# A change to a kernel

A Trainium2 kernel in raw Bass. Each change is traced through the code before it is run; then its result is given, and at the end why.

## The inputs

From the reference program:

~~~python
D_MODEL = 1024
BATCH = 1
SEQ = 1024
DEPTH = 1
CHUNK = 64
POOL_WINDOWS = (2, 4, 8, 16)
POOL_GROUP = 64
D_POOL = POOL_GROUP * len(POOL_WINDOWS)
N_HEADS = 8
HEAD_DIM = 64
D_ATTN = N_HEADS * HEAD_DIM
N_PREV_CHUNKS = 8
BAND = (N_PREV_CHUNKS + 1) * CHUNK
REL_CLIP = 128
N_REL = 2 * REL_CLIP + 1
D_CONV = 256
CONV_WIDTH = 31
D_FF = 4 * D_MODEL
N_BRANCH = 3
IN_SIZES = (D_POOL, D_ATTN, D_ATTN, D_ATTN, 2 * D_CONV, N_BRANCH * D_MODEL)
IN_SPLITS = tuple(int(v) for v in np.cumsum(IN_SIZES)[:-1])
D_IN = int(sum(IN_SIZES))
ALPHA = (2.0 * DEPTH) ** 0.25
BETA = (8.0 * DEPTH) ** -0.25
LN_EPS = 1e-5
NEG_INF = -1e30
kernel_name = "hybrid_chunk_causal_pool_attn_conv_block"
_drawn_inputs = setup_inputs
def setup_inputs(seed: int = 0) -> dict:
    key = jax.random.key(seed)
    ks = jax.random.split(key, 26)
    L, D = DEPTH, D_MODEL
    def nrm(k, shape, scale):
        return jax.random.normal(k, shape, jnp.float32) * scale
    return {
        'x': nrm(ks[0], (BATCH, SEQ, D), 1.0),
        'c': nrm(ks[1], (BATCH, D), 1.0),
        'w_ada': nrm(ks[2], (L, D, 6 * D), 0.5 * D ** -0.5),
        'b_ada': nrm(ks[3], (L, 6 * D), 0.02),
        'w_in': nrm(ks[4], (L, D, D_IN), D ** -0.5),
        'b_gate': nrm(ks[5], (L, N_BRANCH * D), 0.1),
        'w_pool': nrm(ks[6], (L, len(POOL_WINDOWS), POOL_GROUP, POOL_GROUP), POOL_GROUP ** -0.5),
        'pool_scale': 1.0 + nrm(ks[7], (L, D_POOL), 0.1),
        'rel_bias': nrm(ks[8], (L, N_HEADS, N_REL), 0.1),
        'conv_w': nrm(ks[9], (L, CONV_WIDTH, D_CONV), CONV_WIDTH ** -0.5),
        'conv_b': nrm(ks[10], (L, D_CONV), 0.02),
        'conv_ln_g': 1.0 + nrm(ks[11], (L, D_CONV), 0.05),
        'conv_ln_b': nrm(ks[12], (L, D_CONV), 0.02),
        'w_br_pool': nrm(ks[13], (L, D_POOL, D), BETA * D_POOL ** -0.5),
        'w_br_attn': nrm(ks[14], (L, D_ATTN, D), BETA * D_ATTN ** -0.5),
        'w_br_conv': nrm(ks[15], (L, D_CONV, D), BETA * D_CONV ** -0.5),
        'w_o': nrm(ks[16], (L, D, D), BETA * D ** -0.5),
        'ln_mix_g': 1.0 + nrm(ks[17], (L, D), 0.05),
        'ln_mix_b': nrm(ks[18], (L, D), 0.02),
        'w_ff1': nrm(ks[19], (L, D, D_FF), D ** -0.5),
        'b_ff1': nrm(ks[20], (L, D_FF), 0.02),
        'w_ff2': nrm(ks[21], (L, D_FF, D), BETA * D_FF ** -0.5),
        'b_ff2': nrm(ks[22], (L, D), 0.02),
        'ln_ff_g': 1.0 + nrm(ks[23], (L, D), 0.05),
        'ln_ff_b': nrm(ks[24], (L, D), 0.02),
    }
def setup_inputs(seed=0):
    import zlib
    import numpy as np
    out = dict(_drawn_inputs(seed))
    spreads = {}
    factors = {'b_ada': 3.627,
     'b_gate': 8.0,
     'pool_scale': 8.0,
     'rel_bias': 31.624,
     'conv_b': 8.0,
     'conv_ln_g': 34.385,
     'conv_ln_b': 64.0,
     'w_br_attn': 3.407,
     'ln_mix_b': 2.924,
     'b_ff1': 8.0,
     'b_ff2': 8.0,
     'ln_ff_b': 2.849}
    for name, (base, spread) in spreads.items():
        noise = np.random.default_rng([zlib.crc32(name.encode()), seed]).standard_normal(out[name].shape)
        drawn = base * np.exp(spread * noise) if base else spread * noise
        out[name] = __import__('jax').numpy.asarray(drawn.astype(out[name].dtype))
    for name, factor in factors.items():
        out[name] = (out[name] * factor).astype(out[name].dtype)
    return out
~~~

## The kernel

This version passes the check below. Parts that the changes do not touch are left out, as marked.

~~~python
import concourse.bass as bass
from concourse import mybir
from contextlib import ExitStack
SEQ = 1024
D = 1024
P = 128
KT = D // P
ST = SEQ // P
HALF = 512
D_POOL, D_ATTN, D_CONV = 256, 512, 256
CHUNK, N_PREV = 64, 8
HEADS, HEAD_DIM = 8, 64
PAIRS = HEADS // 2
# ... lines 14 to 28 left out
R_CONVB, R_CLNG, R_CLNB, R_PSC = 104, 106, 108, 110
ROWS_A, ROWS_C = 112, 2 * TAPS
N_P1 = 6
N_GATE0 = N_P1 + 3 * PAIRS
N_FF0 = N_GATE0 + 4 * KT
# ... lines 34 to 43 left out
STEPS = 2 * ST
PROJ = 3 * 2 * KT * 3
PER_STEP = PROJ // STEPS
EARLY = 2
N_SENT = ST - 2
# ... lines 49 to 55 stand in the diff
                w_ff1, b_ff1, w_ff2, b_ff2, ln_ff_g, ln_ff_b, out):
    f32, f32r = mybir.dt.float32, mybir.dt.float32r
    ALU, ACT = mybir.AluOpType, mybir.ActivationFunctionType
    KB = 1024
    base = (nc.sbuf_base + 63) // 64 * 64
    top = nc.sbuf_usable_end
    def at(name, shape, dt, offset):
        size = 4
        for n in shape[1:]:
            size *= n
        assert base + offset + size <= top, (name, base + offset + size - top)
        return nc.alloc_sbuf_tensor_at(name, shape, dt, offset=base + offset)
    act_hi = at("act_hi", [P, KT, SEQ], f32r, 0)
    act_lo = at("act_lo", [P, KT, SEQ], f32r, 32 * KB)
    mid = at("mid", [P, KT, SEQ], f32, 64 * KB)
# ... lines 71 to 73 left out
    X = 120 * KB
# ... lines 75 to 87 left out
    bias_rev = [at(f"bias_rev{i}", [P, BAND], f32, X + 64 * KB + 4 * BAND * i) for i in range(2)]
    probs = [at(f"probs{i}", [P, PADDED], f32, X + 68 * KB + 512 + 2560 * i) for i in range(2)]
    pt_hi = at("pt_hi", [P, BAND_BLOCKS, 2, P], f32r, X + 73 * KB + 512)
    pt_lo = at("pt_lo", [P, BAND_BLOCKS, 2, P], f32r, X + 78 * KB + 512)
    PAD = TAPS - 1
# ... lines 93 to 99 stand in the diff
    conv_sum = conv_sig[0]
    br_hi = at("br_hi", [P, KT, SEQ], f32r, X)
    br_lo = at("br_lo", [P, KT, SEQ], f32r, X + 32 * KB)
    gate_z = [at(f"gate_z{i}", [P, SEQ], f32, X + (92 + 4 * i) * KB) for i in range(2)]
    gate = [at(f"gate{i}", [P, SEQ], f32, X + (72 + 4 * i) * KB) for i in range(3)]
# ... lines 105 to 115 left out
    t1_raw, t4_raw, t3_raw, t2_raw = (at(n, [P, ST // 2, KT // 2, P], f32, X + (48 - 8 * i) * KB)
                                      for i, n in enumerate(("t1_raw", "t4_raw", "t3_raw", "t2_raw")))
# ... lines 118 to 125 left out
    p1_copy, u2, u3, u4 = (at(n, [P, HALF], f32, X + (48 + 2 * i) * KB)
                           for i, n in enumerate(("p1_copy", "u2", "u3", "u4")))
# ... lines 128 to 131 left out
    tw_rows = [at(f"tw_rows{i}", [P, 4, HALF], f32, offset) for i, offset in enumerate((X + 64 * KB, 88 * KB))]
# ... lines 133 to 143 left out
    q1, q2, q4 = (at(n, [P, 4, HALF], f32, X + (40 + 8 * i) * KB) for i, n in enumerate(("q1", "q2", "q4")))
# ... lines 145 to 154 left out
    cols = little("cols", [P, ROWS_A + ROWS_C])
# ... lines 156 to 189 left out
        pair, part = divmod(n - N_P1, 3)
# ... lines 191 to 193 left out
    with ExitStack() as ctx:
        ps = ctx.enter_context(nc.psum_tensor("ps", [P, 8, HALF], f32))
# ... lines 196 to 205 left out
        pool_w_in, rel_in, scratch_stored = sem("pool_w_in"), sem("rel_in"), sem("scratch_stored")
# ... lines 207 to 220 left out
        glu_sig_done, glu_done, zp_done, pooled_done = (
            sem("glu_sig_done"), sem("glu_done"), sem("zp_done"), sem("pooled_done"))
        h_done, half_hi, h_free = sem("h_done"), sem("half_hi"), [sem(f"h_free{i}") for i in range(2)]
        vt_done, vt_hi, vt_free = sem("vt_done"), sem("vt_hi"), sem("vt_free")
        scores_done, biased, exp_done, probs_done = (
            sem("scores_done"), sem("biased"), sem("exp_done"), sem("probs_done"))
        pt_done, pt_hi_done, pt_lo_done = sem("pt_done"), sem("pt_hi_done"), sem("pt_lo_done")
        pv_done, o_copied = sem("pv_done"), sem("o_copied")
        q_zeroed, conv_w_done, gate_in = sem("q_zeroed"), sem("conv_w_done"), sem("gate_in")
        means_summed = sem("means_summed")
        pm_done, pm_scaled, tap_done = sem("pm_done"), sem("pm_scaled"), sem("tap_done")
        csum_done, centred, squared, cvar_read = (
            sem("csum_done"), sem("centred"), sem("squared"), sem("cvar_read"))
# ... lines 234 to 237 left out
        g_done, sig_done, y_done, y_used, merged_step = (
            sem("g_done"), sem("sig_done"), sem("y_done"), sem("y_used"), sem("merged_step"))
# ... lines 240 to 329 left out
        def _(sp):
# ... lines 331 to 335 left out
            def load_ada(i):
                if 3 <= i < 7:
                    sp.wait_ge(reduced, ROW_ORDER.index(i - 3) + 1)
                elif i >= 7:
# ... lines 340 to 347 left out
            def load_x(tiles):
                for i in tiles:
                    sp.dma_start(mid[:, i, :], x_rows[i]).then_inc(x_in[i], 16)
            load_ada(0)
            load_x(range(2))
            for row, n, src in ((R_ADA, 48, b_ada), (R_GATE, 24, b_gate), (R_FF1, 32, b_ff1), (R_CONVB, 2, conv_b),
                                (R_CLNG, 2, conv_ln_g), (R_CLNB, 2, conv_ln_b), (R_PSC, 2, pool_scale)):
# ... lines 355 to 368 left out
            sp.dma_start(rel_dram, rel_ext[:, :]).then_inc(scratch_stored, 16)
# ... lines 370 to 372 left out
            def load_bias(pair):
                if pair >= 2:
                    sp.wait_ge(biased, STEPS * (pair - 1))
# ... lines 376 to 379 left out
            sp.wait_ge(scratch_stored, 16)
            load_bias(0)
            load_bias(1)
            load_block(9)
            for n in range(10, N_GATE0 + 3):
                if n == 12:
# ... lines 386 to 392 stand in the diff
                        sp.dma_start(w_pool_bd[lo:lo + 64, g // 2, lo:lo + 64], w_pool[0, g]).then_inc(pool_w_in, 16)
                if n == N_P1 + 10:
                    load_bias(2)
                if n == N_GATE0 + 1:
# ... lines 397 to 401 left out
            sp.wait_ge(w_lo_done, N_GATE0 + 2)
            load_branches((N_GATE0 + 3) % 2, 0)
            with sp.Fori(2, KT) as j_next:
                j = j_next - 1
                first = [sp.snap(j * P + (C_GATE + b * D)) for b in range(3)]
                cut = [sp.snap(j * 4 + (N_GATE0 + b - 1)) for b in range(4)]
                for b in range(4):
# ... lines 409 to 411 left out
                    slot = (N_GATE0 + b) % 2
# ... lines 413 to 438 left out
            sp.wait_ge(scratch_stored, 48)
            for i, t in enumerate((gate_mix, gate_ff)):
# ... lines 441 to 444 left out
            for i in range(ST):
                sp.wait_ge(mg_lo_done, min(KT + i, 2 * LAST + 1))
                sp.dma_start(mid[:, i, :], x_rows[i]).then_inc(x_in[i], 16)
# ... lines 448 to 474 left out
            def spill(t):
                sp.wait_ge(res_done, t + 1)
                sp.dma_start(resid_rows[t], mid[:, t, :]).then_inc(spilled if t < ST - 1 else spilled_end, 16)
# ... lines 478 to 552 left out
        def _(pool):
# ... lines 554 to 564 left out
            for i, cs in enumerate((slice(BAND, PADDED), slice(0, PADDED - BAND))):
# ... lines 566 to 569 left out
            for g, window in enumerate((2, 4, 8, 16)):
# ... lines 571 to 578 left out
            def window_means(c, totals):
# ... lines 580 to 584 left out
                for rows, total in zip(halves, totals):
                    z = z_pool[rows, c, 0:16]
# ... lines 587 to 594 left out
            a, b = mid[:, 3, :], mid[:, 4, :]
            pool.wait_ge(zp_done, 1)
            z = z_pool[:, 0, :]
# ... lines 598 to 604 left out
            pool.wait_ge(pooled_done, 2)
            z = z_pool[:, 1, :]
            shifted_sum(a, z, 1)
            shifted_sum(b, a, 2)
            shifted_sum(a, b, 4)
# ... lines 610 to 616 stand in the diff
            pool.wait_ge(conv_done, 2)
            pool.wait_ge(br_lo_done, KT)
            pool.wait_ge(y_done, 3)
            def load_rows(p):
                rows = w_ff2[0, 2 * p * P:2 * (p + 1) * P, :].rearrange("(i r) d -> r i d", r=P)
# ... lines 622 to 650 left out
            for t in range(ST + 1):
                if t < ST - 1:
                    pool.wait_ge(mix_scaled, t + 1)
                    nc.gpsimd.tensor_tensor(mid[:, t, :], mix_tmp[t % 2][:, :], ln_b[:, :], ALU.add).then_inc(x1_done, 1)
                    pool.wait_ge(x1_done, t + 1)
                if t >= 1:
                    pool.wait_ge(x1_scaled, t)
                    row = mid[:, t - 1, :]
                    nc.gpsimd.tensor_tensor(row, row, ff2_bias[:, :], ALU.add).then_inc(res_done, 1)
                    pool.wait_ge(res_done, t)
            for p in range(FF_PAIRS):
# ... lines 662 to 664 left out
                elif p == 1:
# ... lines 666 to 668 left out
                for i, (a, b, op) in enumerate(((a21, a22, ALU.add), (h_sum[0][:, :], a11, ALU.subtract),
# ... lines 670 to 681 left out
            for quad, t0, half in ((q1, 0, 0), (q2, 4, 0), (q4, 0, 1), (q4, 4, 1)):
                cs = slice(half * HALF, (half + 1) * HALF)
                if quad is q1:
                    pool.wait_ge(q1_saved, 4)
                else:
                    pool.wait_ge(quad_done, 4 if quad is q2 else 8)
# ... lines 688 to 698 left out
        early_per_step = EARLY * 48 // STEPS
        early_after = {24 * (r + 1) // early_per_step - 1: r for r in range(2 * EARLY)}
        LATE_CUTS = [(pair, r) for pair in range(1, PAIRS) for r in (1, 3, 5)] + [(PAIRS, 1)]
        def half_of(pair, i):
            if pair < PAIRS - 1 and i in half_after:
                return pair + 1, half_after[i]
            if pair == PAIRS - 1 and i in early_after:
                return PAIRS, early_after[i]
# ... lines 707 to 715 stand in the diff
                return nc.scalar.activation(out, in_, ACT.Copy, **kw)
            def cut_hi(n):
                act.wait_ge(w_arrived[n % 2], arrived(n))
                if n >= 2:
                    act.wait_ge(*block_used(n - 2))
                copy(w_hi[n % 2][:, :, :], w_raw[n % 2][:, :, :]).then_inc(w_hi_done, 1)
# ... lines 722 to 724 left out
            def norm(count, t, tile, src=mid):
                act.wait_ge(norm_ready, count + 1)
                nc.scalar.activation(tile, src[:, t, :], ACT.Identity, bias=neg_mean[:, t:t + 1],
                                     scale=rstd[:, t:t + 1]).then_inc(normed, 1)
            act.wait_ge(c_in, 16)
            nc.scalar.activation(c_sig[:, :], c_raw[:, :], ACT.Sigmoid).then_inc(head_sb_done, 1)
            def save_ada_row(i):
                act.wait_ge(head_ps_done, (1, 5, 4, 6)[i])
                copy(ada_row[i], ps[0:1, ADA_BANKS[i], :]).then_inc(head_sb_done, 1)
            for i in range(ST + 1):
                if i < ST:
                    take_root(i, i)
                if 1 <= i < ST:
                    norm(i - 1, i - 1, mid[:, i - 1, :])
                if i == 2:
                    save_ada_row(0)
                elif i == 4:
# ... lines 742 to 744 left out
            for k in range(KT):
# ... lines 746 to 753 left out
                nc.scalar.activation(u_tmp[k % 2][:, :], banks(2 * (k % 2)), ACT.Identity, bias=mod[:, k:k + 1],
                                     scale=mod[:, KT + k:KT + k + 1]).then_inc(u_tmp_done, 1)
            for n in range(N_P1):
# ... lines 757 to 764 left out
                if n >= 4:
                    copy(z_pool[:, n - 4, :], src).then_inc(zp_done, 1)
                cut_hi(n + 2)
            def take_half(pair, r):
                hz = 6 * pair + r
                part, half = divmod(r, 2)
                cs = slice(half * HALF, (half + 1) * HALF)
# ... lines 772 to 778 stand in the diff
                        act.wait_ge(scores_done, STEPS * (pair - 1))
                    elif pair == 0:
                        act.wait_ge(partial_done, 10 - N_DIRECT)
                    else:
                        act.wait_ge(partial_done, 12 - N_DIRECT)
                    for h in range(2):
                        ins = copy(q_block(q_hi[pair % 2], h, half), head_rows(src, h), scale=HEAD_DIM ** -0.5)
                    ins.then_inc(half_hi, 1)
                elif part == 1:
                    if pair == 0:
                        act.wait_ge(partial_done, 11 - N_DIRECT)
                    copy(k_hi[pair % 2][:, cs], src).then_inc(half_hi, 1)
                else:
                    copy(mid[:, 5, cs], src).then_inc(h_free[r % 2], 1)
                if pair == PAIRS and r == 3:
                    act.wait_ge(w_arrived[1], arrived(N_GATE0 + 3))
                    act.wait_ge(*block_used(N_GATE0 + 1))
                    copy(w_hi[1][:, 0:6, :], w_raw[1][:, 0:6, :]).then_inc(w_hi_done, 1)
                elif r in (1, 3, 5):
                    cut_hi(N_P1 + 3 * pair + part + 2)
            def take_v(pair, half):
                act.wait_ge(vt_done, 2 * pair + half + 1)
# ... lines 801 to 803 left out
                else:
                    act.wait_ge(scratch_stored, 16)
                if pair >= 2:
                    act.wait_ge(pv_done, ST * (pair - 1))
                copy(v_hi[pair % 2][:, 4 * half:4 * half + 4, :], ps[:, 3, :].rearrange("p (t d) -> p t d", d=P))\
# ... lines 809 to 813 left out
            def cut_branch_hi(k):
                copy(br_hi[:, k, :], mid[:, k, :]).then_inc(br_hi_done, 1)
            N_STEPS = PAIRS * STEPS
            for a in range(N_STEPS + 2):
                pair, i = divmod(a, STEPS)
                if a < N_STEPS:
                    col, cs = a % (2 * STEPS), prob_cols(i)
                    act.wait_ge(biased, a + 1)
                    nc.scalar.activation(probs[a % 2][:, cs], probs[a % 2][:, cs], ACT.Exp,
                                         bias=neg_max[:, col:col + 1], scale=-1.0,
                                         accum_out=row_sum[:, col:col + 1]).then_inc(exp_done, 1)
                if a >= 3 and a % 2 == 1:
                    tile = (a - 3) // 2
                    act.wait_ge(pv_done, tile + 1)
                    if tile == ST:
                        act.wait_ge(pooled_done, 4)
                    ts = slice(tile % ST * P, (tile % ST + 1) * P)
                    for h in range(2):
                        rows = slice(h * HEAD_DIM, (h + 1) * HEAD_DIM)
                        o = ps[rows, 2, 0:2 * P].rearrange("p (c h q) -> p c h q", h=2, q=CHUNK)[:, :, h, :]
                        copy(mid[rows, 2 + tile // ST, ts].rearrange("p (c q) -> p c q", q=CHUNK), o)\
                            .then_inc(o_copied, 1)
                if 1 <= a <= N_STEPS:
                    b = a - 1
                    nb = blocks_of(b % STEPS // 2)
                    act.wait_ge(pt_done, b + 1)
                    if b >= 2:
                        act.wait_ge(pv_done, b // 2)
                    copy(pt_hi[:, BAND_BLOCKS - nb:, b % 2, :], banks(6)[:, 0:nb * P].rearrange("p (b q) -> p b q", q=P))\
                        .then_inc(pt_hi_done, 1)
# ... lines 844 to 856 stand in the diff
                nc.scalar.activation(gate[b][:, :], src, ACT.Sigmoid,
                                     bias=cols[:, bass.ds(j + (R_GATE + 8 * b), 1)]).then_inc(sig_done, 1)
            def cut_gate_hi(j, b):
# ... lines 860 to 874 stand in the diff
            nc.scalar.activation(conv_std[:, :], conv_std[:, :], ACT.Sqrt).then_inc(cstd_done, 1)
            for b in range(EARLY):
                gate_sigmoid(0, b, gate_z[b][:, :])
            act.wait_ge(y_done, 2)
            cut_gate_hi(0, 3)
            for t in range(2):
                act.wait_ge(cnormed, 2 if t == 1 else 1)
                nc.scalar.activation(conv_sig[t][:, :], mid[:, 6 + t, :], ACT.Sigmoid,
                                     bias=cols[:, R_CLNB + t:R_CLNB + t + 1],
                                     scale=cols[:, R_CLNG + t:R_CLNG + t + 1]).then_inc(conv_sig_done, 1)
            for t in range(2):
                act.wait_ge(conv_done, t + 1)
                cut_branch_hi(6 + t)
            act.wait_ge(g_done, 2)
# ... lines 889 to 891 left out
            act.wait_ge(g_done, 3)
# ... lines 893 to 895 left out
            act.wait_ge(g_done, 4)
# ... lines 897 to 901 left out
            def gate_half_step(j, b):
                act.wait_ge(g_done, j * 3 + (b + 1 - EARLY))
                if b == 0:
                    act.wait_ge(w_lo_done, j * 4 + (N_GATE0 + 2))
                gate_sigmoid(j, b, banks(2 * (b % 2)))
            def cut_hi_into(slot, count):
                act.wait_ge(w_arrived[slot], count)
                copy(w_hi[slot][:, :, :], w_raw[slot][:, :, :]).then_inc(w_hi_done, 1)
# ... lines 910 to 923 left out
            def cut_row_hi(k):
                act.wait_ge(row_in[k % 2], 16 * (k // 2 + 1))
                copy(br_hi[:, k, :], row_raw[k % 2][:, :]).then_inc(row_hi_done, 1)
            def cut_merged_hi(k, cs=slice(0, SEQ)):
                act.wait_ge(merged_step, 3 * (k + 1))
                copy(act_hi[:, k, cs], mid[:, k, cs]).then_inc(mg_hi_done, 1)
            act.wait_ge(y_done, 3 * KT)
            act.wait_ge(tw_summed, 6 * FF_PAIRS)
            copy(tmp[1][:, :], banks(2)).then_inc(y2_saved, 1)
# ... lines 933 to 946 left out
            act.wait_ge(g_done, 3 * KT - EARLY)
# ... lines 948 to 957 left out
            def scale_residual(q):
                copy(mid[:, q, :], mid[:, q, :], scale=ALPHA).then_inc(x1_scaled, 1)
# ... lines 960 to 971 left out
            for t in range(ST - 1):
                if t == 1:
                    act.wait_ge(row_in[0], 16 * (KT // 2 + 1))
                    act.wait_ge(row_lo_done, KT)
                    copy(plain_hi[:, :, :], plain_raw[:, :].rearrange("p (k n) -> p k n", n=P)).then_inc(w_hi_done, 1)
# ... lines 977 to 986 left out
            def cut_set_hi(p):
# ... lines 988 to 999 left out
                copy(set_hi[s][:, 2, :, :], raw_of(p)[:, KT // 2:, P:2 * P]).then_inc(set_hi_done, 1)
            def cut_sums_hi(p):
                act.wait_ge(s_added, 4 * (p - FIRST_PAIR + 1))
                copy(set_hi[p % 2][:, 3:7, :, :], sums_of(p)[:, :, :, :]).then_inc(set_hi_done, 1)
# ... lines 1004 to 1019 left out
            def finish_plain(n):
# ... lines 1021 to 1033 left out
                nc.scalar.activation(row, row, ACT.Square).then_inc(sq_done, 1)
            def cut_t_hi(i, out, raw):
                act.wait_ge(t_added, i)
                copy(out, raw).then_inc(t_hi_done, 1)
            def save_first(p):
# ... lines 1039 to 1043 left out
                copy(p1_copy[:, :], ps[:, prod_bank(p, 0), :]).then_inc(p1_saved, 1)
            def finish_h(p, i):
                row, n = h_buf[p % 2][:, i, :], 2 * p + i
                act.wait_ge(post_done, posts_before(p) + 6 + i)
                nc.scalar.activation(row, row, ACT.Relu,
                                     bias=cols[:, R_FF1 + n:R_FF1 + n + 1]).then_inc(relu_done, 1)
                act.wait_ge(relu_done, n + 1)
                nc.scalar.activation(row, row, ACT.Square).then_inc(sq_done, 1)
            def cut_k_hi(q):
# ... lines 1053 to 1058 left out
                copy(part_hi[s][:, :, :], k_raw[rs][:, :, :]).then_inc(k_hi_done, 1)
# ... lines 1060 to 1088 left out
            for q in range(RAWS, PRODUCTS * FF_PAIRS):
                cut_k_hi(q)
                if q == FF_PAIRS + AHEAD:
                    act.wait_ge(k_used, FF_PAIRS)
                    for t in range(4):
                        copy(q1[:, t, :], ps[:, quad_bank(0, t), :]).then_inc(q1_saved, 1)
# ... lines 1095 to 1103 left out
        def _(dve):
# ... lines 1105 to 1152 left out
            def gate_chunk(i):
                dve.wait_ge(reduced, i + 1)
                dve.wait_ge(ada_bias_in, 32)
                half = slice(i % 2 * HALF, i % 2 * HALF + HALF)
# ... lines 1157 to 1161 left out
            def mixer_columns(h):
# ... lines 1163 to 1168 left out
                scale = mod[:, KT + 4 * h:KT + 4 * h + 4]
                nc.vector.tensor_scalar_add(scale, scale, 1.0).then_inc(mod_done, 1)
            dve.wait_ge(head_ps_done, 3)
            nc.vector.tensor_copy(cols[:, 0:ROWS_A], ps[:, 4, 0:ROWS_A])
            nc.vector.tensor_copy(cols[:, ROWS_A:ROWS_A + ROWS_C], ps[:, 5, 0:ROWS_C]).then_inc(cols_done, 1)
# ... lines 1174 to 1189 left out
            def pool_means(c):
                dve.wait_ge(means_summed, 4 * c + 4)
                for half in range(2):
                    rows = slice(64 * half, 64 * half + 64)
                    z, total = z_pool[rows, c, 16:SEQ], mid[rows, 3 + half, 16:SEQ]
                    nc.vector.scalar_tensor_tensor(out=z, in0=total, scalar=inv_count[rows, c, 15:16], in1=z,
                                                   op0=ALU.mult, op1=ALU.subtract).then_inc(pooled_done, 1)
# ... lines 1197 to 1212 left out
            def take_half_lo(pair, r):
                part, half = divmod(r, 2)
                cs = slice(half * HALF, (half + 1) * HALF)
                src, s = ps[:, r % 2, :], pair % 2
                if part < 2 and pair < PAIRS:
# ... lines 1218 to 1226 left out
                    ins.then_inc(h_free[r % 2], 1)
            def take_v_lo(pair, half):
                dve.wait_ge(vt_hi, 2 * pair + half + 1)
                s, ts = pair % 2, slice(4 * half, 4 * half + 4)
                nc.vector.tensor_tensor(v_lo[s][:, ts, :], ps[:, 3, :].rearrange("p (t d) -> p t d", d=P),
                                        f(v_hi[s][:, ts, :]), ALU.subtract).then_inc(vt_free, 1)
# ... lines 1233 to 1244 left out
            for r in range(6):
# ... lines 1246 to 1259 left out
                elif r == 3:
                    conv_tap(1)
            tap = TAPS_AHEAD
            N_STEPS = PAIRS * STEPS
            for a in range(N_STEPS + 1):
                pair, i = divmod(a, STEPS)
                if a < N_STEPS:
                    col, cs = a % (2 * STEPS), prob_cols(i)
                    dve.wait_ge(scores_done, a + 1)
# ... lines 1269 to 1273 left out
                    nc.vector.tensor_tensor_reduce(out=like_scores(probs[a % 2][:, cs], i), in0=score_cols(i),
                                                   in1=like_scores(bias, i),
                                                   scale=-1.0, scalar=3e38, op0=ALU.add, op1=ALU.min,
                                                   accum_out=neg_max[:, col:col + 1]).then_inc(biased, 1)
                if a >= 1 and half_of(*divmod(a - 1, STEPS)):
                    take_half_lo(*half_of(*divmod(a - 1, STEPS)))
                if late_cut(a):
                    cut_lo_after(*half_of(*divmod(a - 1, STEPS)))
                else:
                    for n in range(2 if a == N_STEPS else 1):
                        conv_tap(tap)
                        tap += 1
                if a < N_STEPS:
# ... lines 1287 to 1290 left out
                if a >= 1:
                    b = a - 1
                    nb = blocks_of(b % STEPS // 2)
# ... lines 1294 to 1298 left out
                if a < N_STEPS and i < 2:
# ... lines 1300 to 1304 left out
            nc.vector.tensor_tensor(conv_sum[:, :], mid[:, 6, :], mid[:, 7, :], ALU.add).then_inc(tap_done, 1)
            def cut_branch_lo(k):
                dve.wait_ge(br_hi_done, k + 1)
                nc.vector.tensor_tensor(br_lo[:, k, :], mid[:, k, :], f(br_hi[:, k, :]), ALU.subtract)\
                    .then_inc(br_lo_done, 1)
            def cut_gate_lo(j, b):
                dve.wait_ge(w_hi_done, j * 4 + (N_GATE0 + b + 3))
                nc.vector.tensor_tensor(w_lo[b % 2][:, :, :], w_raw[b % 2][:, :, :], f(w_hi[b % 2][:, :, :]),
                                        ALU.subtract).then_inc(w_lo_done, 1)
            dve.wait_ge(w_hi_done, N_GATE0 + 4)
# ... lines 1315 to 1330 stand in the diff
            for k in range(3, 6):
                cut_branch_lo(k)
            def gate_product(j, y, bank=None):
                dve.wait_ge(y_done, j * 3 + (y + 1))
# ... lines 1335 to 1337 left out
                elif y == 1 and not (isinstance(j, int) and j == 0):
                    dve.wait_ge(merged_step, j * 3)
                dst = mid[:, bass.ds(j, 1), :].rearrange("p o s -> p (o s)") if y == 0 else tmp[0][:, :]
                nc.vector.tensor_tensor(dst, banks((4, 6, 2)[y] if bank is None else bank), gate[y][:, :], ALU.mult).then_inc(y_used, 1)
            def add_product(j, y, src=None):
                out_tile = mid[:, bass.ds(j, 1), :].rearrange("p o s -> p (o s)")
                dve.wait_ge(y_used, j * 3 + (y + 1))
                if y == 2 and src is not None:
                    dve.wait_ge(merged_step, j * 3 + 1)
                nc.vector.tensor_tensor(out_tile, out_tile, (tmp[0] if src is None else src)[:, :], ALU.add).then_inc(merged_step, y)
# ... lines 1348 to 1352 left out
            dve.wait_ge(csum_done, 2)
# ... lines 1354 to 1357 left out
            cut_gate_lo(0, 3)
            dve.wait_ge(centred, 2)
            dve.wait_ge(squared, 2)
            for t in range(2):
                acc = mid[:, 6 + t, :]
                nc.vector.tensor_tensor(acc, acc, conv_std[:, :], ALU.mult).then_inc(cnormed, 1)
            gate_product(0, 0, 6)
            for t in range(2):
                acc = mid[:, 6 + t, :]
                dve.wait_ge(conv_sig_done, t + 1)
                link(nc.vector.tensor_scalar(acc, acc, cols[:, R_CLNG + t:R_CLNG + t + 1],
                                             cols[:, R_CLNB + t:R_CLNB + t + 1], ALU.mult, ALU.add))
                nc.vector.tensor_tensor(acc, acc, conv_sig[t][:, :], ALU.mult).then_inc(conv_done, 1)
            for t in range(2):
                cut_branch_lo(6 + t)
            gate_product(0, 1, 4)
            cut_gate_lo(1, 0)
# ... lines 1375 to 1377 left out
            cut_gate_lo(1, 1)
            cut_gate_lo(1, 2)
            merge(1)
            cut_gate_lo(1, 3)
# ... lines 1382 to 1670 left out
        def _(pe):
# ... lines 1672 to 1680 left out
            def half_cols(h):
                return slice(h * HALF, (h + 1) * HALF)
# ... lines 1683 to 1739 left out
            for k in range(KT):
# ... lines 1741 to 1743 left out
                for h in range(2):
                    ins = product(ps[:, 4 + h, :], (w_part(0, k), act_part(k, half_cols(h))), k == 0, k == KT - 1)
# ... lines 1746 to 1748 left out
            for n in range(1, N_P1):
# ... lines 1750 to 1752 left out
                elif n == 4:
# ... lines 1754 to 1756 left out
                for h in range(2):
                    for k in range(KT):
                        ins = product(ps[:, 2 * (n % 2) + h, :], (w_part(n, k), act_part(k, half_cols(h))),
# ... lines 1760 to 1764 left out
            def project(pair, m):
                part, r = divmod(m, 48)
                half, kk = divmod(r, 24)
                k, term = divmod(kk, 3)
                n, hz = N_P1 + 3 * pair + part, 2 * part + half
# ... lines 1770 to 1773 left out
                (sh, sl), (mh, ml) = w_part(n, k), act_part(k, half_cols(half))
# ... lines 1775 to 1778 left out
            def wait_bank(pair, r):
                if pair == 0 and r < 2:
                    pe.wait_ge(zp_done, 1)
                else:
                    pe.wait_ge(h_free[r % 2], 3 * pair + r // 2)
            def transpose_v(pair, half):
                if half == 0:
                    for b in range(2):
# ... lines 1787 to 1794 stand in the diff
                    ts = slice((4 * half + t) * P, (4 * half + t + 1) * P)
                    ins = nc.tensor.transpose(ps[:, 3, t * P:(t + 1) * P], mid[:, 5, ts], ident[:, :])
                ins.then_inc(vt_done, 1)
            def scores(a):
                pair, i = divmod(a, STEPS)
                s, width = pair % 2, width_of(i)
                if i == 0:
                    if pair < 2:
                        pe.wait_ge(q_zeroed, 4 * (pair + 1))
                    for b in range(2):
                        pe.wait_ge(h_free[b], 3 * pair + 2)
# ... lines 1806 to 1808 left out
                else:
                    pe.wait_ge(biased, a)
# ... lines 1811 to 1818 left out
                ins.then_inc(scores_done, 1)
            def transpose_probs(a):
# ... lines 1821 to 1825 left out
                nb = blocks_of(a % STEPS // 2)
# ... lines 1827 to 1830 left out
            def weigh(tile):
                pair, t = divmod(tile, ST)
# ... lines 1833 to 1835 left out
                if t == 0:
                    pe.wait_ge(vt_free, 2 * pair + 2)
                if tile >= 1:
                    pe.wait_ge(o_copied, 2 * tile)
# ... lines 1840 to 1845 left out
                                  b == 0, b == nb - 1)
                ins.then_inc(pv_done, 1)
            for m in range(PROJ):
                project(0, m)
# ... lines 1850 to 1864 stand in the diff
                return ins
            def gate_half(b, h, ks=range(KT)):
                for k in ks:
                    ins = product(ps[:, 2 * (b % 2) + h, :], (w_part(b, k), act_part(k, half_cols(h))),
                                  k == 0, k == KT - 1)
                return ins
            def between(a, part):
                pair, i = divmod(a, STEPS)
                per = PER_STEP if pair < PAIRS - 1 else early_per_step
                if pair < PAIRS:
                    for m in range(per * i + part * (per // 2), per * i + (per if part else per // 2)):
                        project(pair + 1, m)
            for a in range(N_STEPS + 2):
                pair, i = divmod(a, STEPS)
                if a < N_STEPS:
# ... lines 1880 to 1883 left out
                if a == N_STEPS:
                    pe.wait_ge(h_free[0], 3 * PAIRS + EARLY)
                    pe.wait_ge(w_lo_done, N_GATE0 + 3)
                    gate_half(2, 0, range(3))
                if 1 <= a <= N_STEPS:
# ... lines 1889 to 1904 stand in the diff
                    cs = half_cols(h)
                    for k in range(k0, k1):
                        ins = product(ps[:, bank + h, :], (part(k), (br_hi[:, k, cs], br_lo[:, k, cs])),
                                      k == k0, k == k1 - 1)
                ins.then_inc(y_done, 1)
            def branches(j):
                pe.wait_ge(w_lo_done, j * 4 + (N_GATE0 + 4))
                for y, bank in enumerate((4, 6, 2)):
# ... lines 1913 to 1918 stand in the diff
            branch(0, lambda k: w_part(3, k), 6)
# ... lines 1920 to 1928 stand in the diff
            gate_half(0, 1).then_inc(g_done, 1)
            pe.wait_ge(w_lo_done, N_GATE0 + 6)
            pe.wait_ge(cvar_read, 1)
            gate_half(1, 0)
            gate_half(1, 1).then_inc(g_done, 1)
# ... lines 1934 to 1937 left out
            pe.wait_ge(w_lo_done, N_GATE0 + 7)
            pe.wait_ge(sig_done, 4)
            gate_half(2, 0)
            gate_half(2, 1).then_inc(g_done, 1)
            pe.wait_ge(y_used, 3)
            branches(1)
            with pe.Fori(2, LAST) as j:
                for b in range(3):
                    pe.wait_ge(w_lo_done, j * 4 + (N_GATE0 + b + 1))
                    if b == 2:
                        pe.wait_ge(sig_done, j * 3 + 1)
                    gate_half(b, 0)
                    gate_half(b, 1).then_inc(g_done, 1)
                branches(j)
            pe.wait_ge(w_lo_done, N_LAST + 1)
            for y, (k0, k1, bank) in enumerate(((0, 2, 4), (2, 6, 6), (6, 8, 2))):
                pe.wait_ge(y_used, 3 * (LAST - 1) + y + 1)
                for h in range(2):
                    cs = half_cols(h)
                    for k in range(k0, k1):
                        ins = product(ps[:, bank + h, :], (w_part(0, k), (br_hi[:, k, cs], br_lo[:, k, cs])),
                                      k == k0, k == k1 - 1)
                ins.then_inc(y_done, 1)
            for b in range(3):
# ... lines 1962 to 1964 left out
                elif b == 2:
                    pe.wait_ge(sig_done, 3 * LAST + 1)
                for h in range(2):
                    for k in range(KT):
                        ins = product(ps[:, 2 * (b % 2) + h, :], (w_part(b + 1, k), act_part(k, half_cols(h))),
# ... lines 1970 to 1972 left out
                ins.then_inc(g_done, 1)
# ... lines 1974 to 2116 left out
~~~

## The check

Each version is built for the chip and then run in the instruction-level simulator with its race detector on. The run must end, and the outputs must be finite and agree with the reference within bounds. A version can fail by a data race, a semaphore race, a deadlock, NaN or inf, wrong values, a read of memory that it has not written, or a refusal by the build. The simulator fills memory that was never written with NaN and refuses most reads of bytes that still belong to an earlier tile. The race detector takes semaphore waits and drains, with what follows from them, as order. Queue order serves between TensorE's matmuls and transposes, except in the row-tile case below; on another engine it does not order a compute instruction's write after an earlier compute instruction's read, whatever the distance. It also counts as data races, when nothing orders them, two engines on one PSUM bank and 32-partition quadrant, reads included; two matmuls from different row tiles of one tiling mode into one bank and quadrant; and two Pool instructions in which different Q7 cores both read or both write the same 16 partitions, the cores being counted from each operand's start partition. A wait on an engine's compute instruction covers its earlier compute instructions. Most reads of SBUF or PSUM bytes last written under another tensor's name are refused, padding included.

## Change 1, to the kernel above

~~~diff
--- before.py
+++ after.py
@@ -49,7 +49,7 @@
 N_DIRECT = 3
 ROW_ORDER = (0, 2, 1, 3)
 ADA_BANKS = (0, 2, 1, 6)
-MIX_STEP = 24
+MIX_BANKS = (3, 4, 5, 1)
 TAPS_AHEAD = 2
 def trunk_layer(nc, x, c, w_ada, b_ada, w_in, b_gate, w_pool, pool_scale, rel_bias, conv_w, conv_b,
                 conv_ln_g, conv_ln_b, w_br_pool, w_br_attn, w_br_conv, w_o, ln_mix_g, ln_mix_b,
@@ -93,7 +93,7 @@
     h_pad = at("h_pad", [P, 2, PAD + SEQ], f32, X + 83 * KB + 512)
     ada_row = [h_pad[0:1, i // 2, PAD + i % 2 * HALF:PAD + (i % 2 + 1) * HALF] for i in range(4)]
     z_pool = mid[:, 0:2, :]
-    w_pool_bd = at("w_pool_bd", [P, 2, P], f32, X + 92 * KB)
+    w_pool_bd = at("w_pool_bd", [P, 2, P], f32, X + 16 * KB)
     sq = at("sq", [P, 2, SEQ], f32, X + 64 * KB)
     conv_sig = [at(f"conv_sig{i}", [P, SEQ], f32, X + (84 + 4 * i) * KB) for i in range(2)]
     conv_std = conv_sig[1]
@@ -386,7 +386,7 @@
                     sp.wait_ge(gates_done, 4)
                     for i, t in enumerate((gate_mix, gate_ff)):
                         sp.dma_start(gate_dram[i:i + 1, :], t[0:1, :]).then_inc(scratch_stored, 16)
-                if n == 14:
+                if n == N_GATE0 + 2:
                     sp.wait_ge(consts_done, 6)
                     for g in range(4):
                         lo = 64 * (g % 2)
@@ -610,7 +610,7 @@
             shifted_sum(b, a, 8, slice(64, P))
             window_means(1, (a, b))
             zero_q(1)
-            pool.wait_ge(scratch_stored, 48)
+            pool.wait_ge(scores_done, 3 * STEPS)
             nc.gpsimd.memset(w_pool_bd[:, :, :], 0.0).then_inc(consts_done, 1)
             pool.wait_ge(consts_done, 6)
             pool.wait_ge(sig_done, EARLY)
@@ -707,9 +707,6 @@
             return None
         def late_cut(a):
             return a >= 1 and a - 1 < PAIRS * STEPS and half_of(*divmod(a - 1, STEPS)) in LATE_CUTS
-        def pool_mix_unit(a):
-            u = (a - MIX_STEP) // 2
-            return u if a >= MIX_STEP and a % 2 == 0 and u < 4 else None
         @block.scalar
         def _(act):
             def copy(out, in_, **kw):
@@ -772,7 +769,7 @@
                 src = ps[:, r % 2, :]
                 act.wait_ge(h_done, hz + 1)
                 if pair == PAIRS:
-                    act.wait_ge(pm_scaled, 4)
+                    act.wait_ge(scratch_stored, 48)
                     copy(gate_z[part][:, cs], src).then_inc(h_free[r % 2], 1)
                 elif part == 0:
                     if pair >= 2:
@@ -844,13 +841,14 @@
                 if a < N_STEPS and i < 2:
                     take_v(pair, i)
                 if a == N_STEPS:
+                    for u in range(4):
+                        t, half = divmod(u, 2)
+                        act.wait_ge(pm_done, u + 1)
+                        copy(mid[:, t, half * HALF:(half + 1) * HALF], ps[:, MIX_BANKS[u], :],
+                             scale=cols[:, R_PSC + t:R_PSC + t + 1]).then_inc(pm_scaled, 1)
+                    act.wait_ge(pm_scaled, 4)
                     cut_branch_hi(0)
                     cut_branch_hi(1)
-                if pool_mix_unit(a) is not None:
-                    t, half = divmod(pool_mix_unit(a), 2)
-                    act.wait_ge(pm_done, 2 * t + half + 1)
-                    copy(mid[:, t, half * HALF:(half + 1) * HALF], ps[:, 3, :],
-                         scale=cols[:, R_PSC + t:R_PSC + t + 1]).then_inc(pm_scaled, 1)
                 if half_of(pair, i):
                     take_half(*half_of(pair, i))
             def gate_sigmoid(j, b, src):
@@ -860,15 +858,16 @@
                 act.wait_ge(w_arrived[b % 2], gate_arrived(j, b + 2) if b < 2 else gate_arrived(j + 1, b - 2))
                 copy(w_hi[b % 2][:, :, :], w_raw[b % 2][:, :, :]).then_inc(w_hi_done, 1)
             act.wait_ge(o_copied, N_STEPS)
-            for k in range(2, 6):
+            cut_branch_hi(2)
+            for t in range(2):
+                act.wait_ge(centred, t + 1)
+                nc.scalar.activation(sq[:, t, :], mid[:, 6 + t, :], ACT.Square).then_inc(squared, 1)
+            for k in range(3, 6):
                 cut_branch_hi(k)
             act.wait_ge(g_done, 1)
             cut_gate_hi(0, 2)
             act.wait_ge(tap_done, 2 * TAPS)
             gate_sigmoid(0, 2, banks(0))
-            for t in range(2):
-                act.wait_ge(centred, t + 1)
-                nc.scalar.activation(sq[:, t, :], mid[:, 6 + t, :], ACT.Square).then_inc(squared, 1)
             act.wait_ge(br_lo_done, 3)
             copy(conv_w_hi[:, :, :], w_raw[1][:, 6:8, :]).then_inc(conv_w_done, 1)
             act.wait_ge(cvar_read, 1)
@@ -1315,16 +1314,16 @@
             nc.vector.tensor_tensor(w_lo[1][:, 0:6, :], w_raw[1][:, 0:6, :], f(w_hi[1][:, 0:6, :]), ALU.subtract)\
                 .then_inc(w_lo_done, 1)
             cut_branch_lo(0)
-            cut_branch_lo(1)
-            cut_gate_lo(0, 2)
             dve.wait_ge(csum_done, 1)
             for t in range(2):
                 acc = mid[:, 6 + t, :]
                 nc.vector.scalar_tensor_tensor(out=acc, in0=banks(4), scalar=-1.0 / D_CONV, in1=acc,
                                                op0=ALU.mult, op1=ALU.add).then_inc(centred, 1)
+            cut_branch_lo(1)
             cut_branch_lo(2)
             dve.wait_ge(squared, 2)
             nc.vector.tensor_tensor(sq[:, 0, :], sq[:, 0, :], sq[:, 1, :], ALU.add).then_inc(squared, 1)
+            cut_gate_lo(0, 2)
             dve.wait_ge(conv_w_done, 1)
             nc.vector.tensor_tensor(conv_w_lo[:, :, :], w_raw[1][:, 6:8, :], f(conv_w_hi[:, :, :]), ALU.subtract)\
                 .then_inc(conv_w_done, 1)
@@ -1787,8 +1786,6 @@
                         pe.wait_ge(h_free[b], 3 * pair + 3)
                     if pair == 0:
                         pe.wait_ge(zp_done, 2)
-                    elif pair * STEPS > MIX_STEP:
-                        pe.wait_ge(pm_scaled, 4)
                 if 2 * pair + half > 0:
                     pe.wait_ge(vt_free, 2 * pair + half)
                 for t in range(4):
@@ -1850,15 +1847,15 @@
                 if m in (23, 71, 119):
                     reduce_chunk(9 + m // 48)
             N_STEPS = PAIRS * STEPS
-            def mix_pool(u):
-                if u == 0:
-                    pe.wait_ge(vt_free, 2 * (MIX_STEP // STEPS + 1))
-                    pe.wait_ge(pooled_done, 4)
-                    pe.wait_ge(pool_w_in, 64)
-                else:
-                    pe.wait_ge(pm_scaled, u)
-                nc.tensor.matmul(ps[:, 3, :], w_pool_bd[:, u // 2, :], z_pool[:, u // 2, half_cols(u % 2)],
-                                 start=True, stop=True).then_inc(pm_done, 1)
+            def mix_pool():
+                pe.wait_ge(pooled_done, 4)
+                pe.wait_ge(pool_w_in, 64)
+                pe.wait_ge(vt_free, 2 * PAIRS)
+                pe.wait_ge(biased, N_STEPS)
+                pe.wait_ge(h_free[1], 3 * PAIRS + EARLY)
+                for u, bank in enumerate(MIX_BANKS):
+                    nc.tensor.matmul(ps[:, bank, :], w_pool_bd[:, u // 2, :], z_pool[:, u // 2, half_cols(u % 2)],
+                                     start=True, stop=True).then_inc(pm_done, 1)
             def conv_sums(bank, src):
                 for h in range(2):
                     ins = nc.tensor.matmul(ps[:, bank + h, :], ones_row[:, :], src[:, half_cols(h)], start=True, stop=True)
@@ -1889,16 +1886,14 @@
                     transpose_probs(a - 1)
                 if a < N_STEPS and i < 2:
                     transpose_v(pair, i)
-                if pool_mix_unit(a) is not None:
-                    mix_pool(pool_mix_unit(a))
                 between(a, 1)
                 if a == N_STEPS:
+                    mix_pool()
                     gate_half(2, 0, range(3, KT))
-            pe.wait_ge(h_free[1], 3 * PAIRS + EARLY)
-            gate_half(2, 1).then_inc(g_done, 1)
-            pe.wait_ge(biased, N_STEPS)
+            pe.wait_ge(pm_scaled, 4)
             pe.wait_ge(tap_done, 2 * TAPS + 1)
             conv_sums(4, conv_sum).then_inc(csum_done, 1)
+            gate_half(2, 1).then_inc(g_done, 1)
             def branch(y, part, bank):
                 k0, k1 = ((0, 2), (2, 6), (6, 8))[y]
                 for h in range(2):
@@ -1913,6 +1908,9 @@
                     if y == 2:
                         pe.wait_ge(sig_done, j * 3 + 2)
                     branch(y, lambda k: w_part(3, k), bank)
+            pe.wait_ge(squared, 3)
+            pe.wait_ge(o_copied, N_STEPS)
+            conv_sums(2, sq[:, 0, :]).then_inc(csum_done, 1)
             pe.wait_ge(w_lo_done, N_GATE0 + 4)
             pe.wait_ge(br_lo_done, 2)
             pe.wait_ge(pt_lo_done, N_STEPS)
@@ -1920,9 +1918,6 @@
             pe.wait_ge(w_lo_done, N_GATE0 + 5)
             pe.wait_ge(sig_done, 1)
             gate_half(0, 0)
-            pe.wait_ge(squared, 3)
-            pe.wait_ge(o_copied, N_STEPS)
-            conv_sums(2, sq[:, 0, :]).then_inc(csum_done, 1)
             pe.wait_ge(br_lo_done, 6)
             pe.wait_ge(centred, 2)
             branch(1, lambda k: w_part(3, k), 4)
~~~

### Trace

1. The hunks, in diff order.
 - Constants: `MIX_STEP` goes; `MIX_BANKS = (3, 4, 5, 1)` arrives.
 - `w_pool_bd` moves from X+92 KB to X+16 KB and stays 1 KB per partition.
 - SP: the `w_pool` DMAs move from n == 14 to n == N_GATE0 + 2 = 20.
 - Pool: the memset of `w_pool_bd` waits `scores_done` 3*STEPS = 48 instead of `scratch_stored` 48.
 - `pool_mix_unit` goes.
 - ACT `take_half` for pair 4 waits `scratch_stored` 48 instead of `pm_scaled` 4.
 - ACT at a == 64 copies four mix units from banks 3, 4, 5, 1 into mid tiles 0 and 1.
 - ACT tail: the squares move ahead of branch cuts 3 to 5.
 - DVE tail: the centring moves ahead of `cut_branch_lo(1)`, and `cut_gate_lo(0, 2)` moves behind the square sum.
 - PE: `transpose_v` loses its `pm_scaled` wait; `mix_pool()` runs once at a == 64; the first conv sums go before `gate_half(2, 1)`; the second go before `branch(0, ...)`.

2. New place of `w_pool_bd`. `br_hi` starts at X with 4 KB per k, so X+16 KB is the first 1 KB of `br_hi[:, 4, :]`. The earlier owners of X to X+64 KB are declared in lines 75 to 87, left out. A wait on 48 scores covers scores(0) to scores(47), hence pairs 0, 1 and 2. Q and K use slot `pair % 2`, and pair 3 uses slot 1, so slot 0 of Q or K is dead after score 47. Pair 4's halves go to `gate_z`, not to Q or K. The wait fits a slot-0 Q or K buffer; which buffer it is cannot be read here.

3. Who writes `w_pool_bd` before its read? Pool memsets all of it under its own name, `.then_inc(consts_done, 1)`; SP waits `consts_done` 6 and sends four diagonal blocks, 16 each; PE waits `pool_w_in` 64. Zeros and weights are both in place. The next owner, `cut_branch_hi(4)`, comes on ACT after `pm_done` 4, so after all four matmuls have read the weights. This closes.

4. Does the later DMA make a cycle? SP at n = 20 needs `consts_done` 6, which needs score 47. Scores through 47 need projections of pairs 0 to 2, blocks up to 14. Work on pair 3, blocks 15 to 17, is interleaved there and is loaded at n ≤ 17. Block 20 is first wanted by `cut_hi(20)` in `take_half(4, 1)`. `early_per_step` = 2*48//16 = 6, so `early_after` places r = 0, 1, 2, 3 at i = 3, 7, 11, 15; `cut_hi(20)` falls at a = 48+7 = 55. PE has issued score 47 long before, and Pool's preceding work hangs on early pooling and q zeroing. No instruction needed for score 47 depends on block 20. No deadlock here.

5. `gate_z` at X+92 KB. The old `pm_scaled` wait protected the weights there. `scratch_stored` totals 16 (rel) + 32 (two gate rows) = 48, so the new wait is for every printed increment. This is the wait that Pool's memset at that address used before. Did `pm_scaled` also carry `pooled_done`? ACT itself waits `pooled_done` 4 at tile == ST, a = 19, before a = 51. That order survives.

6. Banks at a == 64.
 - Bank 3 held V transposes: `vt_free` 2*PAIRS = 8 counts all eight DVE reads, each behind ACT's `vt_hi`.
 - Banks 4 and 5 held scores, read by DVE; `biased` 64 is the last.
 - Bank 1 held odd halves. `h_free[1]` gets 3 per pair for four pairs, then r = 1 and r = 3 of pair 4: 14 = 3*PAIRS + EARLY.
 - Bank 0 holds the half-open group `gate_half(2, 0, range(3))`. The Trainium skill's PSUM page confines a first matmul's clearing to the bank it writes, so mixing in banks 3, 4, 5, 1 leaves that sum alone, and `range(3, KT)` continues it.
 - Bank 2 (weigh) and banks 6 and 7 (probs) are not touched.

7. Can `mix_pool` and ACT wait on each other? `h_free[1]` 14 is given by ACT at a = 63, ahead of the cut in that call. At a = 64 ACT waits `pt_done` 64, whose transpose PE issues before `between` and `mix_pool`. ACT then waits `pm_done` 1 to 4, which need nothing of ACT's a = 64. The last PV, tile 31, is taken by ACT at a = 65, after these copies. PE reaches `pm_scaled` 4 only after its loop. No cycle.

8. Mix writes in place. Unit u writes the half of mid tile u//2 that matmul u read, after `pm_done` u+1. `pooled_done` 4 orders the means before the matmuls. `cut_branch_hi(0)` and `(1)` follow ACT's own wait on `pm_scaled` 4. Closed. ACT reading bank 3 while PE writes bank 4 concerns different banks.

9. Bank reuse after the loop. `conv_sums(4, ...)` writes banks 4 and 5 behind `pm_scaled` 4, so ACT has read both. `gate_half(2, 1)` writes bank 1 behind the same wait; its weights were awaited at a == 64 with `w_lo_done` 21. `conv_sums(2, ...)` writes banks 2 and 3: `o_copied` 64 frees bank 2, `pm_scaled` 4 frees bank 3. `branch(1, ..., 4)` keeps `centred` 2. The next writers of banks 2 and 3, `gate_half(1, 0)` and `gate_half(1, 1)`, keep `cvar_read` 1.

10. Removed wait in `transpose_v`. It kept pair 2 or 3 off bank 3 while mixing used it. Mixing now follows all eight `vt_free`, so it guards nothing.

11. Tail order, run by hand. DVE: lo cut of branch weights (`w_lo_done` 22), `cut_branch_lo(0)`, `csum_done` 1, centred 1 and 2, lo 1, lo 2 (needs `br_hi_done` 3), `squared` 2, sum giving 3, then `cut_gate_lo(0, 2)` (needs `w_hi_done` 23). ACT: hi 2, `centred` 1 and 2, squares 1 and 2, hi 3 to 5, `g_done` 1, `cut_gate_hi(0, 2)`. PE: csum 1, `g_done` 1, `squared` 3, csum 2, `branch(0)`, then `w_lo_done` 23. csum 1 needs `tap_done` and `pm_scaled`, both given before DVE or ACT waits for it; `g_done` 1 comes before PE waits `squared` 3. Every wait is met.

12. Are the squares too early for `sq` at X+64 to X+72 KB? It covers `bias_rev` and parts of both `probs`. `biased` 64 ends the bias reads; `pt_done` 64, awaited by ACT, ends the probability transposes. `centred` implies `csum_done`, which implies `tap_done` 2*TAPS + 1. The sum is awaited by PE through `squared` 3. Also, `conv_sum`'s read of mid 6 and 7 is ordered before centring through PE's csum.

13. Weights: `cut_gate_hi(0, 2)` still overwrites slot 0 after `g_done` 1, so after both halves of `gate_half(2, ...)`. `cut_gate_lo` follows `w_hi_done` 23, so `w_lo[0]` is also free. The `w_lo_done` order 22, 23 is unchanged. ACT's `br_lo_done` 3 still names lo cuts 0, 1, 2.

14. Weighing. Every shown wait matches the new bank or position, and no cycle appears. The riskiest access is Pool's memset at X+16 KB, whose earlier tenant is in left-out lines; `pool.wait_ge(scores_done, 3 * STEPS)` closes it if that tenant is a slot-0 Q or K buffer. The bank reuse closes on `pe.wait_ge(pm_scaled, 4)`. The forecast is a pass, with a race at the hidden tenant as the remaining risk.

Verdict before the run: it passes the check (chance of passing: 86 in 100).

### Result

The version passed the check. It also gave the right result on a Trainium2 chip.

## Why change 1 passed

A near version deadlocked:

~~~text
DeadlockException: Deadlock detected!
simulate(): machine quiescent with 11 timeline(s) still parked — deadlock:
  Core 0: ACT waits for an instruction of its own.
  The program has branches, so an instruction said to be still to come may never run.
  Core 0: ACT is stuck at I-2270 (Activation, kernel.py:713): pm_scaled (Sem177) is 0 and must be >= 4. ACT I-2368 (Activation, kernel.py:713) would add 1, but comes 61 instructions after this wait, on the same engine; 3 more instructions would add to it.
[cut]
~~~

From that version to this one:

~~~diff
--- before.py
+++ after.py
@@ -94,5 +94,5 @@
     ada_row = [h_pad[0:1, i // 2, PAD + i % 2 * HALF:PAD + (i % 2 + 1) * HALF] for i in range(4)]
     z_pool = mid[:, 0:2, :]
-    w_pool_bd = at("w_pool_bd", [P, 2, P], f32, X + 92 * KB)
+    w_pool_bd = at("w_pool_bd", [P, 2, P], f32, X + 16 * KB)
     sq = at("sq", [P, 2, SEQ], f32, X + 64 * KB)
     conv_sig = [at(f"conv_sig{i}", [P, SEQ], f32, X + (84 + 4 * i) * KB) for i in range(2)]
@@ -387,5 +387,5 @@
                     for i, t in enumerate((gate_mix, gate_ff)):
                         sp.dma_start(gate_dram[i:i + 1, :], t[0:1, :]).then_inc(scratch_stored, 16)
-                if n == 14:
+                if n == N_GATE0 + 2:
                     sp.wait_ge(consts_done, 6)
                     for g in range(4):
@@ -611,5 +611,5 @@
             window_means(1, (a, b))
             zero_q(1)
-            pool.wait_ge(scratch_stored, 48)
+            pool.wait_ge(scores_done, 3 * STEPS)
             nc.gpsimd.memset(w_pool_bd[:, :, :], 0.0).then_inc(consts_done, 1)
             pool.wait_ge(consts_done, 6)
@@ -770,5 +770,5 @@
                 act.wait_ge(h_done, hz + 1)
                 if pair == PAIRS:
-                    act.wait_ge(pm_scaled, 4)
+                    act.wait_ge(scratch_stored, 48)
                     copy(gate_z[part][:, cs], src).then_inc(h_free[r % 2], 1)
                 elif part == 0:
~~~

The easiest break was ACT waiting for its own later work. The four mix copies, the only printed increments of `pm_scaled`, now run at a == 64, but `take_half` for pair 4 first runs at a = 48 + 3 = 51. The near version still had `act.wait_ge(pm_scaled, 4)` there. Its message says this: ACT stuck at I-2270 with `pm_scaled` 0, the first increment at I-2368 on the same engine, three more after it. The deciding rule is from the code and the message: a queue cannot pass a wait that only its own later instructions meet.

`act.wait_ge(scratch_stored, 48)` removes that, since those increments are SP's. Dropping the old wait is safe only because `w_pool_bd` left X + 92 KB, the first 1 KB of `gate_z[0]`; left there, the copy could overwrite weights before `mix_pool` reads them (not run). At X + 16 KB the next owner is `br_hi[:, 4, :]`, written after ACT has met `pm_done` 4. The memset accordingly waits for 48 scores, and SP's DMAs move to n = 20. At n == 14 SP would wait for score 47 while PE's queue ahead of it needs blocks 15 and later: likely a deadlock (not run).

The trace in hindsight. The forecast was right. Steps 3, 5 and 7 carry it: the weights are read before `br_hi` takes the bytes, the pair-4 wait rests on SP, and a == 64 has no cycle. None says that the old `pm_scaled` wait at a = 51 would block ACT on its own a == 64 copies. Step 12 is false in "parts of both `probs`": `sq` ends at X + 72 KB, so it covers all of `probs[0]` (X + 68.5 to 71 KB) and at most 1 KB of `probs[1]`; its ordering argument stands. Steps 2 and 14 rest on left-out lines for the tenant at X + 16 KB, step 6 on an unprinted score bank. The clean run settles both doubts for the checker.

To carry over. When increments move later on an engine, look for waits on that semaphore earlier in the same engine's queue. If such a wait guarded shared bytes, check that the buffer moved and that its new neighbours are ordered.
